# A change to a kernel

A Trainium2 kernel in Tile. Each change is traced through the code before it is run; then its result is given, and at the end why.

## The inputs

From the reference program:

~~~python
D_MODEL = 1024
BATCH = 1
SEQ = 2048
DEPTH = 1
D_MIX = 2 * D_MODEL
M_WIDTH = D_MIX // 2
M_HEADS = 4
M_HD = M_WIDTH // M_HEADS
M_CHUNK = 64
CONV_K = 4
A_WIDTH = D_MIX - M_WIDTH
A_HEADS = 8
A_VHD = A_WIDTH // A_HEADS
A_QKD = A_VHD // 2
Q_BLOCK = 128
N_BUCKETS = 32
MAX_DIST = 128
EPS = 1e-6
SPLIT_SIZES = (M_WIDTH, M_WIDTH, M_WIDTH, M_WIDTH, M_WIDTH, M_HEADS, M_HEADS,
               A_WIDTH, A_WIDTH, A_WIDTH, A_WIDTH)
D_IN = 5 * M_WIDTH + 2 * M_HEADS + 4 * A_WIDTH
kernel_name = "hymba_mlstm_diffattn_hybrid"
_drawn_inputs = setup_inputs
def setup_inputs(seed: int = 0) -> dict:
    key = jax.random.key(seed)
    ks = jax.random.split(key, 20)
    f32 = jnp.float32
    nrm = lambda k, s: jax.random.normal(k, s, f32)
    return {
        "x": nrm(ks[0], (BATCH, SEQ, D_MODEL)),
        "c": nrm(ks[1], (BATCH, D_MODEL)),
        "norm_w": 1.0 + 0.02 * nrm(ks[2], (DEPTH, D_MODEL)),
        "w_ada": 0.3 * D_MODEL ** -0.5 * nrm(ks[3], (DEPTH, D_MODEL, 3 * D_MODEL)),
        "b_ada": 0.01 * nrm(ks[4], (DEPTH, 3 * D_MODEL)),
        "w_in": D_MODEL ** -0.5 * nrm(ks[5], (DEPTH, D_MODEL, D_IN)),
        "b_i": 0.1 * nrm(ks[6], (DEPTH, M_HEADS)),
        "b_f": jnp.linspace(3.0, 6.0, M_HEADS, dtype=f32)[None, :] + 0.1 * nrm(ks[7], (DEPTH, M_HEADS)),
        "conv_q_w": CONV_K ** -0.5 * nrm(ks[8], (DEPTH, CONV_K, M_WIDTH)),
        "conv_k_w": CONV_K ** -0.5 * nrm(ks[9], (DEPTH, CONV_K, M_WIDTH)),
        "m_norm_w": 1.0 + 0.02 * nrm(ks[10], (DEPTH, M_WIDTH)),
        "lambda_q1": 0.1 * nrm(ks[11], (DEPTH, A_QKD)),
        "lambda_k1": 0.1 * nrm(ks[12], (DEPTH, A_QKD)),
        "lambda_q2": 0.1 * nrm(ks[13], (DEPTH, A_QKD)),
        "lambda_k2": 0.1 * nrm(ks[14], (DEPTH, A_QKD)),
        "a_norm_w": 1.0 + 0.02 * nrm(ks[15], (DEPTH, A_VHD)),
        "rel_bias": 0.5 * nrm(ks[16], (N_BUCKETS, A_HEADS)),
        "w_out": D_MIX ** -0.5 * nrm(ks[17], (DEPTH, D_MIX, D_MODEL)),
        "final_norm_w": 1.0 + 0.02 * nrm(ks[18], (D_MODEL,)),
    }
def setup_inputs(seed=0):
    import zlib
    import numpy as np
    out = dict(_drawn_inputs(seed))
    spreads = {}
    factors = {'norm_w': 8.0,
     'b_ada': 8.0,
     'b_i': 200.0,
     'b_f': 2.739,
     'conv_q_w': 4.28,
     'conv_k_w': 4.174,
     'm_norm_w': 150.683,
     'lambda_q1': 6.966,
     'lambda_k1': 8.0,
     'lambda_q2': 8.0,
     'lambda_k2': 8.0,
     'a_norm_w': 120.134,
     'rel_bias': 5.043,
     'final_norm_w': 25.344}
    for name, (base, spread) in spreads.items():
        noise = np.random.default_rng([zlib.crc32(name.encode()), seed]).standard_normal(out[name].shape)
        drawn = base * np.exp(spread * noise) if base else spread * noise
        out[name] = __import__('jax').numpy.asarray(drawn.astype(out[name].dtype))
    for name, factor in factors.items():
        out[name] = (out[name] * factor).astype(out[name].dtype)
    return out
~~~

## The kernel

This version passes the check below. Parts that the changes do not touch are left out, as marked.

~~~python
import heapq
import numpy as np
import concourse.bass as bass
import concourse.tile as tile
from concourse import mybir
F32 = mybir.dt.float32
F32R = mybir.dt.float32r
AF = mybir.ActivationFunctionType
ALU = mybir.AluOpType
AX = mybir.AxisListType
PSUM = bass.MemoryType.PSUM
DRAM = bass.MemoryType.DRAM
P = 128
S = 2048
D = 1024
NT = S // P
KT = D // P
MH = 4
MD = 256
AH = 8
EPS = 1e-6
BIG = 1e30
C_MQ, C_MK, C_MV, C_MO, C_MZ, C_MI = 0, 1024, 2048, 3072, 4096, 5120
C_AQ = 5128
C_AK, C_AV, C_AZ = C_AQ + 1024, C_AQ + 2048, C_AQ + 3072
def bucket_table():
# ... lines 27 to 30 left out
    b = np.where(n < 16, n, large)
    t = np.zeros((33, 384), np.float32)
    for xx in range(383):
        nn = 255 - xx
        if nn >= 0:
            t[b[nn], xx] = 1.0
        else:
            t[32, xx] = 1.0
    t[32, 383] = 1.0
    return t
NR = 36864
NF = 14888
ATT = 16384
W0 = 28672
MST = 8192
SML = 10272
RAW = 11296
TMP = 13344
def shaped(a, shape):
    if len(shape) == 2:
        return a.rearrange("p (a b) -> p a b", a=shape[0])
    if len(shape) == 3:
        return a.rearrange("p (a b c) -> p a b c", a=shape[0], b=shape[1])
    return a
class Lane:
    def __init__(self, prog, name):
        self.prog, self.name = prog, name
    def __getattr__(self, method):
        def note(*args, **kwargs):
            self.prog.note(self.name, method, args, kwargs)
        return note
class Program:
    LANES = ("tensor", "vector", "scalar", "gpsimd", "sync")
    CELL = {"SB": 32, "PSUM": 512, "DRAM": 512}
    SELF = {"tensor": 0.0, "vector": 130.0, "scalar": 150.0, "gpsimd": 130.0, "sync": 0.0}
    CROSS = {"tensor": 420.0, "vector": 180.0, "scalar": 200.0, "gpsimd": 180.0, "sync": 100.0}
    def __init__(self):
        self.ops = []
        self.wrote, self.read = {}, {}
        self.hold = None
        for n in self.LANES:
            setattr(self, n, Lane(self, n))
# ... lines 73 to 100 left out
    def width(ap):
        n = 1
        for d in ap.shape[1:]:
            n *= d
        return n
# ... lines 106 to 156 left out
        ops = self.ops
# ... lines 158 to 203 left out
    def issue(self, nc):
        for k in self.order():
            lane, method, args, kwargs = self.ops[k][:4]
            getattr(getattr(nc, lane), method)(*args, **kwargs)
class K:
    def __init__(self, tc, ins, out):
        self.tc = tc
        self.nc = Program()
        self.i = ins
        self.out = out
    def r(self, off, shape):
        return shaped(self.ar[:, off:off + int(np.prod(shape))], shape)
    def f(self, off, shape, dt=F32, parts=P):
        a = self.af[0:parts, off:off + int(np.prod(shape))]
        return shaped(a if dt is F32 else a.bitcast(dt), shape)
    def split(self, hi, lo, src, scale=1.0, lo_eng=None):
        nc = self.nc
        nc.scalar.activation(hi, src, AF.Copy, scale=scale)
        hf = hi.bitcast(F32)
        if scale == 1.0:
            (lo_eng or nc.vector).tensor_tensor(lo, src, hf, op=ALU.subtract)
        else:
            nc.vector.scalar_tensor_tensor(lo, src, scale, hf, op0=ALU.mult, op1=ALU.subtract)
    def build(self):
        tc, nc = self.tc, self.nc
        with tc.tile_pool(name="cst", bufs=1) as cst, \
             tc.tile_pool(name="ps", bufs=1, space=PSUM) as ps, \
             tc.tile_pool(name="dr", bufs=1, space=DRAM) as dr, \
# ... lines 232 to 234 left out
            self.ar = cst.tile([P, NR], F32R, name="ar")
            self.af = cst.tile([P, NF], F32, name="af")
            self.banks()
            self.constants()
            self.columns()
            self.load_x(0)
            for g in range(4):
                self.adaln(g)
                at = len(nc.ops) - 1
                self.make_h(0, (2 * g, 2 * g + 1))
            nc.hold = at
            self.load_x(1)
            self.make_h(1)
            self.spill_h(0)
            self.spill_h(1)
            self.phase_a(0)
            self.gate_rows(0)
            self.late_constants()
            self.bias_tiles()
            self.out_gate()
            self.load_x(2)
            self.load_x(3)
            self.make_h(2)
            self.make_h(3)
            self.spill_h(2)
            self.spill_h(3)
            self.attention(0)
            self.phase_a(1)
            self.gate_rows(1)
            self.gates()
            self.attention(1)
            self.phase_m(0)
            self.phase_m(1)
            self.mlstm()
            self.out_proj()
            nc.issue(tc.nc)
    def scratch(self):
        dr = self.dr
        def d(name, shape):
            return dr.tile(shape, F32, name=name)
        self.dQ = [d(f"dQ{h}", [2, P, S]) for h in range(AH)]
# ... lines 276 to 282 left out
        self.dG = [d(f"dG{t}", [P, 8, 512]) for t in range(4)]
        self.dH = [d(f"dH{t}", [2, P, KT, 512]) for t in range(4)]
        self.dC = [d(f"dC{t}", [P, 8, 512]) for t in range(4)]
        self.dB = d("dB", [P, D])
        self.dT = [d(f"dT{h}", [P * 513]) for h in range(AH)]
        self.dM = d("dM", [64, P])
    def banks(self):
        ps = self.ps
        self.ring = {
            "S": [ps.tile([P, 1024], F32, name=f"ps_S{j}") for j in range(2)],
            "tr": [ps.tile([P, 512], F32, name="ps_tr")],
            "pv": [ps.tile([P, 512], F32, name="ps_pv")],
            "pj": [ps.tile([P, 512], F32, name=f"ps_pj{j}") for j in range(2)],
        }
        self.ring["mm"] = [t[:, j * 512:(j + 1) * 512] for t in self.ring["S"] for j in range(2)]
        self.ring["hh"] = self.ring["mm"] + self.ring["tr"] + self.ring["pv"]
        self.turn = {t: 0 for t in self.ring}
    def psum(self, tag, name=None):
        r = self.ring[tag]
        self.turn[tag] += 1
        return r[self.turn[tag] % len(r)]
    def constants(self):
        nc, cst = self.nc, self.cst
        from concourse.masks import make_identity
        self.ident = cst.tile([P, P], F32, name="ident")
        make_identity(self.tc.nc, self.ident)
        self.ones = cst.tile([P, P], F32, name="ones")
        nc.gpsimd.memset(self.ones, 1.0)
        self.half = cst.tile([P, 8], F32, name="half")
        nc.gpsimd.memset(self.half, -0.5)
        self.tri = cst.tile([P, P], F32, name="tri")
        nc.gpsimd.affine_select(self.tri, self.ones, pattern=[[1, P]], compare_op=ALU.is_ge,
                                fill=0.0, base=0, channel_multiplier=-1)
        self.hst = cst.tile([P, 3, NT], F32, name="hst")
        self.halo = cst.tile([P, 16, 3], F32, name="halo")
        nc.gpsimd.memset(self.halo, 0.0)
    def late_constants(self):
        nc, cst = self.nc, self.cst
        cw = self.cols[:, 104:168]
        nc.vector.tensor_scalar(cw[:, 0:32], cw[:, 0:32], 1.0 / 64.0, None, op0=ALU.mult)
        self.cw = cw.rearrange("p (j k c) -> p j k c", j=2, k=4)
        self.mnw = self.cols[:, 96:104]
        nc.vector.tensor_scalar(self.mnw, self.mnw, 0.25, None, op0=ALU.mult)
        self.anw = self.cols[:, 168:169]
        nc.vector.tensor_scalar(self.anw, self.anw, 0.4, None, op0=ALU.mult)
        self.bif = cst.tile([P, 8], F32, name="bif")
        nc.sync.dma_start(out=self.bif[:, 0:4], in_=self.i["b_i"][0:1, :].to_broadcast([P, 4]))
        nc.sync.dma_start(out=self.bif[:, 4:8], in_=self.i["b_f"][0:1, :].to_broadcast([P, 4]))
        lq = self.f(MST, [4, 64])
        for j, nm in enumerate(("lambda_q1", "lambda_k1", "lambda_q2", "lambda_k2")):
            nc.sync.dma_start(out=lq[:, j, :], in_=self.i[nm][0:1, :].to_broadcast([P, 64]))
        lt = self.f(MST + 256, [2, 64])
        ls = cst.tile([P, 2], F32, name="ls")
        self.nlam = cst.tile([P, 1], F32, name="nlam")
        for j in range(2):
            nc.vector.tensor_tensor(lt[:, j, :], lq[:, 2 * j, :], lq[:, 2 * j + 1, :], op=ALU.mult)
        nc.vector.tensor_reduce(ls, lt, axis=AX.X, op=ALU.add)
        nc.scalar.activation(ls, ls, AF.Exp)
        nc.vector.tensor_tensor(self.nlam, ls[:, 1:2], ls[:, 0:1], op=ALU.subtract)
        nc.vector.tensor_scalar(self.nlam, self.nlam, -0.2, None, op0=ALU.add)
    def rsqrt(self, dst, src, scale, n, tmp):
        nc = self.nc
        nc.vector.tensor_scalar(tmp, src, scale, EPS, op0=ALU.mult, op1=ALU.add)
        nc.gpsimd.tensor_tensor(dst, tmp, self.half[:, :n], op=ALU.pow)
    def ht(self, slot, lo):
        return self.r(slot * 8192 + lo * 4096, [KT, 512])
    def wring(self, lo):
        return self.r(W0 + lo * 3072, [KT, 3 * P])
    def columns(self):
        nc, cst = self.nc, self.cst
        self.cols = cst.tile([P, 169], F32, name="cols")
        i = self.i
        sets = (((0, i["c"][0]), (32, i["b_ada"][0, 0:2048]), (64, i["norm_w"][0]), (96, i["m_norm_w"][0])),
                ((0, i["conv_q_w"][0].rearrange("k c -> (k c)")), (32, i["conv_k_w"][0].rearrange("k c -> (k c)")),
                 (64, i["a_norm_w"][0])))
        for n, (vecs, parts) in enumerate(zip(sets, (104, 65))):
            rows = self.f(RAW + n * P, [P], parts=parts)
            if n == 0:
                nc.gpsimd.memset(rows, 0.0)
            for at, src in vecs:
                nc.sync.dma_start(out=rows[at:at + src.shape[0] // P, :], in_=src.rearrange("(k p) -> k p", p=P))
            pt = self.psum("pj")
            nc.tensor.transpose(pt[:, 0:parts], rows, self.ident[0:parts, 0:parts])
            nc.vector.tensor_copy(self.cols[:, 104 * n:104 * n + parts], pt[:, 0:parts])
        c8 = self.cols[:, 0:8]
        th = cst.tile([P, KT], F32, name="cth")
        nc.scalar.activation(th, c8, AF.Tanh, scale=0.5)
        self.sc = cst.tile([P, KT], F32, name="sc")
        nc.vector.scalar_tensor_tensor(self.sc, th, 1.0, c8, op0=ALU.add, op1=ALU.mult)
        nc.vector.tensor_scalar(self.sc, self.sc, 0.5, None, op0=ALU.mult)
        self.shift = cst.tile([P, KT], F32, name="shift")
        self.gsc = cst.tile([P, KT], F32, name="gsc")
    def adaln(self, g):
        nc = self.nc
        acc = self.f(SML + 512 * (g % 2), [2, 256])
        for s in range(2):
            slab = self.f((0, 2048, MST)[(2 * g + s) % 3], [4, 2, 256])
            rows = self.i["w_ada"][0, s * 512:(s + 1) * 512, :]
            for q in range(2):
# ... lines 382 to 384 left out
            for j in range(4):
                k = 4 * s + j
                if k == 0:
                    nc.vector.tensor_scalar(acc, slab[:, j], self.sc[:, 0:1], None, op0=ALU.mult)
                else:
                    nc.vector.scalar_tensor_tensor(acc, slab[:, j], self.sc[:, k:k + 1], acc,
                                                   op0=ALU.mult, op1=ALU.add)
        pm = self.psum("pj")
        ks = slice(2 * g, 2 * g + 2)
        for q, dst in ((1, self.gsc), (0, self.shift)):
            for j in range(2):
                nc.tensor.matmul(pm[:, 2 * q + j:2 * q + j + 1], acc[:, q, j * P:(j + 1) * P], self.ones[:, 0:1],
                                 start=True, stop=True)
            nc.vector.tensor_tensor(dst[:, ks], pm[:, 2 * q:2 * q + 2],
                                    self.cols[:, 32 + 8 * q + 2 * g:34 + 8 * q + 2 * g], op=ALU.add)
        nc.vector.scalar_tensor_tensor(self.gsc[:, ks], self.gsc[:, ks], 1.0,
                                       self.cols[:, 64 + 2 * g:66 + 2 * g], op0=ALU.add, op1=ALU.mult)
    def load_x(self, tg):
        nc = self.nc
        x = self.i["x"][0]
        junk = self.f(TMP, [1024]) if tg else self.ring["S"][0]
        ss, tmp, rr = (self.hst[:, q, 4 * tg:4 * tg + 4] for q in range(3))
        for j in range(4):
            t = tg * 4 + j
            xt = self.f(4096 * (1 - tg % 2) + 1024 * j, [1024])
            nc.sync.dma_start(out=xt, in_=x[t * P:(t + 1) * P, :])
            nc.scalar.activation(junk, xt, AF.Square, accum_out=ss[:, j:j + 1])
            self.rsqrt(rr[:, j:j + 1], ss[:, j:j + 1], 1.0 / D, 1, tmp[:, j:j + 1])
            nc.vector.tensor_scalar(xt, xt, rr[:, j:j + 1], None, op0=ALU.mult)
    def make_h(self, tg, ks=range(KT)):
        nc = self.nc
        ybuf = [self.f((TMP if tg == 0 else MST) + 512 * j, [512]) for j in range(3)]
        xt = [self.f(4096 * (1 - tg % 2) + 1024 * j, [1024]) for j in range(4)]
        for k in ks:
            pt = self.psum("hh" if tg == 0 else "pj")
            for j in range(4):
                nc.tensor.transpose(pt[:, j * P:(j + 1) * P], xt[j][:, k * P:(k + 1) * P], self.ident)
            y = ybuf[k % 3]
            nc.scalar.activation(y, pt, AF.Identity, bias=self.shift[:, k:k + 1], scale=self.gsc[:, k:k + 1])
            hi = self.ht(tg % 2, 0)[:, k, :]
            if tg == 0:
                nc.scalar.activation(hi, y, AF.Copy)
            else:
                nc.vector.tensor_copy(hi, y)
            eng = nc.vector if k % 2 and tg else nc.gpsimd
            eng.tensor_tensor(self.ht(tg % 2, 1)[:, k, :], y, hi.bitcast(F32), op=ALU.subtract)
    def spill_h(self, tg):
        for lo in range(2):
            self.nc.sync.dma_start(out=self.dH[tg][lo], in_=self.ht(tg % 2, lo).bitcast(F32))
    def load_h(self, half):
        for tg in (2 * half, 2 * half + 1):
            for lo in range(2):
                self.nc.sync.dma_start(out=self.ht(tg % 2, lo).bitcast(F32), in_=self.dH[tg][lo])
    def out_gate(self):
        nc = self.nc
        ga, gb = self.f(4096, [1024]), self.f(5120, [1024])
        for k in range(KT):
            slab = self.f(6144 + 1024 * (k % 2), [1024])
            nc.sync.dma_start(out=slab, in_=self.i["w_ada"][0, k * P:(k + 1) * P, 2048:3072])
            if k == 0:
                nc.vector.tensor_scalar(ga, slab, self.sc[:, 0:1], None, op0=ALU.mult)
            else:
                nc.vector.scalar_tensor_tensor(ga, slab, self.sc[:, k:k + 1], ga, op0=ALU.mult, op1=ALU.add)
        nc.sync.dma_start(out=gb, in_=self.i["b_ada"][0:1, 2048:3072].to_broadcast([P, 1024]))
        for n in range(2):
            pg = self.psum("pv")
            cs = slice(n * 512, (n + 1) * 512)
            nc.tensor.matmul(pg, self.ones, ga[:, cs], start=True, stop=True)
            nc.vector.tensor_tensor(gb[:, cs], pg, gb[:, cs], op=ALU.add)
        nc.sync.dma_start(out=self.dB, in_=gb)
    def gate_rows(self, half):
        nc, cst = self.nc, self.cst
        G = self.r(34816, [KT, 16])
        if half == 0:
            gw = self.f(TMP + 1024, [KT, 8])
            nc.sync.dma_start(out=gw, in_=self.i["w_in"][0, :, C_MI:C_MI + 8].rearrange("(k p) c -> p k c", p=P))
            nc.vector.tensor_copy(G[:, :, 0:8], gw)
            nc.vector.tensor_tensor(G[:, :, 8:16], gw, G[:, :, 0:8].bitcast(F32), op=ALU.subtract)
            self.pre = cst.tile([P, NT, 8], F32, name="pre")
        gr = self.f(TMP, [1024], parts=16)
        for tg in range(2):
            pg = self.psum("tr")
            n = 0
            for k in range(KT):
                for lo in range(2):
                    nc.tensor.matmul(pg[0:16, :], G[:, k, :], self.ht(tg, lo)[:, k, :],
                                     start=(n == 0), stop=(n == 15))
                    n += 1
            nc.vector.tensor_copy(gr[:, tg * 512:(tg + 1) * 512], pg[0:16, :])
        pt = self.psum("tr")
        ptv = pt[:, 0:128].rearrange("p (c g) -> p c g", g=16)
        for c in range(8):
            nc.tensor.transpose(ptv[:, c, :], gr[:, c * P:(c + 1) * P], self.ident[0:16, 0:16])
        pre = self.pre[:, 8 * half:8 * half + 8, :]
        nc.vector.tensor_copy(pre, ptv[:, :, 8:16])
        nc.vector.tensor_tensor(pre, ptv[:, :, 0:8], pre, op=ALU.add)
    def gates(self):
        nc, cst = self.nc, self.cst
        ao = TMP
        def tmp_(n, parts=P):
            nonlocal ao
            a = self.f(ao, [n], parts=parts)
            ao += n
            return a
        pre = self.pre
        nc.vector.tensor_tensor(pre, pre, self.bif.unsqueeze(1).to_broadcast([P, NT, 8]), op=ALU.add)
        def t64(name):
            return cst.tile([P, 64], F32, name=name)
# ... lines 493 to 520 left out
        bl = cst.tile([64, 1], F32, name="bl")
# ... lines 522 to 534 left out
        nc.vector.tensor_tensor(rows[:, 3, :], rows[:, 0, :], rows[:, 2, :], op=ALU.max)
        p2 = self.psum("tr", "ps_r2")
        nc.tensor.transpose(p2[0:64, 0:1], rows[:, 2, :], self.ident[0:1, 0:1])
        mp = cst.tile([64, 1], F32, name="mp")
        nc.vector.tensor_copy(mp, p2[0:64, 0:1])
        nc.vector.tensor_scalar(cm, cm, mp, None, op0=ALU.max)
        nc.sync.dma_start(out=self.dM, in_=cm)
        p3 = self.psum("pv", "ps_r3")
        nc.tensor.transpose(p3[:, 0:64], cm, self.ident[0:64, 0:64])
        nc.tensor.matmul(p3[:, 64:192], self.ones[0:1, :], rows[:, 2:4, :], start=True, stop=True)
        mall = tmp_(192)
        nc.vector.tensor_copy(mall, p3[:, 0:192])
        self.g_u = u
        self.g_iw, self.g_fl, self.g_ws, self.g_dc = (t64(f"ge{j}") for j in range(4))
        M, mprev, ML = mall[:, 0:64], mall[:, 64:128], mall[:, 128:192]
        nc.vector.tensor_tensor(self.g_iw, mprev, M, op=ALU.subtract)
        nc.vector.tensor_tensor(self.g_fl, b, M, op=ALU.add)
        nc.vector.tensor_tensor(self.g_ws, u, ML, op=ALU.subtract)
        nc.vector.tensor_tensor(self.g_dc, mprev, ML, op=ALU.subtract)
        nc.scalar.activation(self.g_iw, self.g_iw, AF.Exp)
        nc.scalar.activation(self.g_fl, self.g_fl, AF.Exp, scale=-1.0)
        nc.scalar.activation(self.g_ws, self.g_ws, AF.Exp)
        nc.scalar.activation(self.g_dc, self.g_dc, AF.Exp)
    def load_w(self, c0, slot, ncol=P):
        nc = self.nc
        w = self.i["w_in"][0]
        for j in range(ncol // P):
            raw = self.f(RAW + (self.nw % 2) * 1024, [KT, P])
            self.nw += 1
            cs = slice((slot + j) * P, (slot + j + 1) * P)
            hi, lo = self.wring(0)[:, :, cs], self.wring(1)[:, :, cs]
            hold, nc.hold = nc.hold, (nc.hold if self.nw > 2 else None)
            nc.sync.dma_start(out=raw, in_=w[:, c0 + j * P:c0 + (j + 1) * P].rearrange("(k p) c -> p k c", p=P))
            nc.hold = hold
            nc.scalar.activation(hi, raw, AF.Copy)
            nc.gpsimd.tensor_tensor(lo, raw, hi.bitcast(F32), op=ALU.subtract)
        cs = slice(slot * P, slot * P + ncol)
        return self.wring(0)[:, :, cs], self.wring(1)[:, :, cs]
    def proj_c(self, w, slot, name):
        nc = self.nc
        hi, lo = w
        pj = self.psum("pj", name)
        h0, h1 = self.ht(slot, 0), self.ht(slot, 1)
        for k in range(KT):
            nc.tensor.matmul(pj, hi[:, k, :], h0[:, k, :], start=(k == 0), stop=False)
            nc.tensor.matmul(pj, hi[:, k, :], h1[:, k, :], start=False, stop=False)
            nc.tensor.matmul(pj, lo[:, k, :], h0[:, k, :], start=False, stop=(k == KT - 1))
        return pj
    def proj_t(self, w, slot, j2, name):
        nc = self.nc
        hi, lo = w
        pj = self.psum("pj", name)
        h0, h1 = self.ht(slot, 0), self.ht(slot, 1)
        for j in range(2):
            ts = slice((2 * j2 + j) * P, (2 * j2 + j + 1) * P)
            o = pj[:, j * 256:(j + 1) * 256]
            for k in range(KT):
                nc.tensor.matmul(o, h0[:, k, ts], hi[:, k, :], start=(k == 0), stop=False)
                nc.tensor.matmul(o, h0[:, k, ts], lo[:, k, :], start=False, stop=False)
                nc.tensor.matmul(o, h1[:, k, ts], hi[:, k, :], start=False, stop=(k == KT - 1))
        return pj
    def phase_a(self, half):
        nc = self.nc
        if half == 0:
            self.nw, self.wa, self.wc = 0, 0, 2
        tgs = (2 * half, 2 * half + 1)
        st = 0
        def stage():
            nonlocal st
            st += 1
            o = MST + (st % 2) * 1024
            return self.f(o, [512], F32R), self.f(o + 512, [512], F32R)
        def head_qk(c0, slot, dst, scale, nm):
            w = self.load_w(c0, slot)
            for tg in tgs:
                pj = self.proj_c(w, tg % 2, f"ps_a{nm}_{tg}")
                hi, lo = stage()
                self.split(hi, lo, pj, scale)
                ts = slice(tg * 512, (tg + 1) * 512)
                nc.sync.dma_start(out=dst[0][:, ts], in_=hi.bitcast(F32))
                nc.sync.dma_start(out=dst[1][:, ts], in_=lo.bitcast(F32))
        def head_z(h, slot):
            w = self.load_w(C_AZ + P * h, slot)
            for tg in tgs:
                pj = self.proj_c(w, tg % 2, f"ps_az{h}_{tg}")
                hi, lo = stage()
                th, zg = hi.bitcast(F32), lo.bitcast(F32)
                nc.scalar.activation(th, pj, AF.Tanh, scale=0.5)
                nc.vector.scalar_tensor_tensor(zg, th, 1.0, pj, op0=ALU.add, op1=ALU.mult)
                nc.sync.dma_start(out=self.dZ[h][:, tg * 512:(tg + 1) * 512], in_=zg)
        a, c = self.wa, self.wc
        for pr in range(AH // 2):
            h0 = 2 * pr
            head_qk(C_AQ + P * h0, c, self.dQ[h0], -0.125, f"q{h0}")
            head_qk(C_AQ + P * (h0 + 1), a, self.dQ[h0 + 1], -0.125, f"q{h0 + 1}")
            head_qk(C_AK + P * h0, 1, self.dK[h0], 1.0, f"k{h0}")
            head_qk(C_AK + P * (h0 + 1), c, self.dK[h0 + 1], 1.0, f"k{h0 + 1}")
            w = self.load_w(C_AV + 256 * pr, min(a, 1), 256)
            for tg in tgs:
                for j2 in range(2):
                    pj = self.proj_t(w, tg % 2, j2, f"ps_av{pr}_{tg}_{j2}")
                    hi, lo = stage()
                    self.split(hi, lo, pj)
                    t0 = tg * 512 + j2 * 256
                    for s, buf in ((0, hi), (1, lo)):
                        bv = buf.bitcast(F32).rearrange("p (j h e) -> p j h e", j=2, h=2)
                        for hh in range(2):
                            nc.sync.dma_start(
                                out=self.dV[h0 + hh][s][t0:t0 + 256, :].rearrange("(j p) e -> p j e", p=P),
                                in_=bv[:, :, hh, :])
            head_z(h0, c)
            head_z(h0 + 1, 1)
            a, c = c, a
        self.wa, self.wc = a, c
    def bias_tiles(self):
        nc, cst = self.nc, self.cst
        rb = cst.tile([33, AH], F32, name="rb")
        nc.gpsimd.memset(rb, BIG)
        rl = cst.tile([32, AH], F32, name="rl")
        nc.sync.dma_start(out=rb[0:32, :], in_=self.i["rel_bias"])
        nc.sync.dma_start(out=rl, in_=self.i["rel_bias"][31:32, :].to_broadcast([32, AH]))
        nc.vector.tensor_tensor(rb[0:32, :], rl, rb[0:32, :], op=ALU.subtract)
        tb = self.f(SML, [384], parts=33)
        nc.sync.dma_start(out=tb, in_=self.i["bucket_table"])
        lh = self.f(SML + 384, [P], parts=33)
        sb = self.f(SML + 512, [384])
        for h in range(AH):
            nc.vector.tensor_scalar(lh, self.ones[0:33, :], rb[:, h:h + 1], None, op0=ALU.mult)
            pb = self.psum("tr", f"ps_T{h}")
            nc.tensor.matmul(pb[:, 0:384], lh, tb, start=True, stop=True)
            nc.vector.tensor_copy(sb, pb[:, 0:384])
            dst = self.dT[h].rearrange("(p c) -> p c", c=513)[:, 0:384]
            nc.sync.dma_start(out=dst, in_=sb)
    def attention(self, half):
        nc, cst = self.nc, self.cst
        ke_ = S // 2 * (half + 1)
        Kt = self.r(ATT, [2, S])
        Vt = self.r(ATT + 4096, [2, NT, P])
        qbuf = [self.r(ATT + 8192 + 1024 * j, [2, 2, 256]) for j in range(2)]
        wbuf = [(self.r(o, [512]), self.r(o + 512, [512]))
                for o in (ATT + 10240, ATT + 11264, 34944, 35968)[:3]]
        en = ke_
        ebuf = [self.f(en * j, [en]) for j in range(4)]
        T = self.f(SML, [256])
        zt = self.f(SML + 256, [256])
        sqb = self.f(SML + 512, [256])
        dgb = sqb
        c_ = self.f(SML + 768, [256])
        NS = 4
        if half == 0:
            self.nwb = 0
            self.at_small = (
                [cst.tile([P, 4], F32, name=f"mn{j}") for j in range(NS)],
                [cst.tile([P, 1], F32, name=f"nm{j}") for j in range(NS)],
                [cst.tile([P, 2, 2], F32, name=f"Z{j}") for j in range(NS)],
                [cst.tile([P, 2], F32, name=f"rZ{j}") for j in range(NS)],
                [cst.tile([P, 6], F32, name=f"ss{j}") for j in range(2)])
        mnt, nmt, Zt, rt, sst = self.at_small
        ne = 0
        nm_i = 0
        for h in range(AH):
            for m in range(2):
                for s in range(2):
                    nc.sync.dma_start(out=Kt[s * 64:(s + 1) * 64, m, 0:ke_].bitcast(F32),
                                      in_=self.dK[h][s][m * 64:(m + 1) * 64, 0:ke_])
            for s in range(2):
                nc.sync.dma_start(out=Vt[:, s, 0:ke_ // P].bitcast(F32),
                                  in_=self.dV[h][s][0:ke_, :].rearrange("(t p) e -> p t e", p=P))
            nc.sync.dma_start(out=T, in_=self.dT[h][127:127 + P * 512].rearrange("(p c) -> p c", c=512)[:, 0:256])
            for pi in range(4 * half, 4 * half + 4):
                q0 = pi * 256
                Qt = qbuf[pi % 2]
                for m in range(2):
                    for r in range(2):
# ... lines 709 to 713 left out
                for bq in range(2):
# ... lines 715 to 722 left out
                    Z = Zt[sid]
# ... lines 724 to 765 left out
                    w.append(e[0])
                pv = self.psum("pv", f"ps_o{h}_{pi}")
                o = pv[:, 0:256]
                for g in range(pi + 1):
                    last = g == pi
                    tr = self.psum("tr", f"ps_w{h}_{pi}_{g}")
                    blocks = [(2 * g, 0), (2 * g, 1)] + ([] if last else [(2 * g + 1, 0)]) + [(2 * g + 1, 1)]
                    for n, (kb, bq) in enumerate(blocks):
                        nc.tensor.transpose(tr[:, n * P:(n + 1) * P], w[bq][:, kb * P:(kb + 1) * P], self.ident)
                    nn = len(blocks) * P
                    hi, lo = wbuf[self.nwb % 3]
                    self.nwb += 1
                    nc.scalar.activation(hi[:, 0:nn], tr[:, 0:nn], AF.Copy)
                    nc.vector.tensor_tensor(lo[:, 0:nn], tr[:, 0:nn], hi[:, 0:nn].bitcast(F32), op=ALU.subtract)
                    for kk in range(2):
                        kb = 2 * g + kk
                        cs = slice(kk * 256, nn) if kk else slice(0, 256)
                        oo = o[:, 128:256] if (last and kk) else o
                        nc.tensor.matmul(oo, Vt[:, 0, kb, :], hi[:, cs], start=(g == 0 and kk == 0), stop=False)
                        nc.tensor.matmul(oo, Vt[:, 0, kb, :], lo[:, cs], start=False, stop=False)
                        nc.tensor.matmul(oo, Vt[:, 1, kb, :], hi[:, cs], start=False, stop=(last and kk == 1))
                nc.scalar.activation(sqb, o, AF.Square)
                ps = self.psum("tr", f"ps_ss{h}_{pi}")
                for bq in range(2):
                    nc.tensor.matmul(ps[:, bq:bq + 1], sqb[:, bq * P:(bq + 1) * P], self.ones[:, 0:1],
                                     start=True, stop=True)
                s6 = sst[pi % 2]
                self.rsqrt(s6[:, 2:4], ps[:, 0:2], 1.0 / P, 2, s6[:, 0:2])
                for bq in range(2):
                    nc.gpsimd.tensor_scalar(dgb[:, bq * P:(bq + 1) * P], self.ident, s6[:, 2 + bq:3 + bq], 1.0,
                                            op0=ALU.mult, op1=ALU.mult)
                nc.vector.scalar_tensor_tensor(c_, o, self.anw, zt, op0=ALU.mult, op1=ALU.mult)
                nc.tensor.matmul(pv[:, 256:512], self.ones, dgb, start=True, stop=True)
                nc.vector.tensor_tensor(c_, pv[:, 256:512], c_, op=ALU.mult)
                nc.sync.dma_start(out=self.dA[pi // 2][:, h, (pi % 2) * 256:(pi % 2 + 1) * 256], in_=c_)
    def phase_m(self, half):
        nc = self.nc
        bufs = [(self.f(MST + 1040 * j, [515]), self.f(MST + 1040 * j + 516, [512])) for j in range(2)]
        nb = 0
        def stage():
            nonlocal nb
            nb += 1
            return bufs[nb % 2]
        def conv(qk, hm, sub, slot):
            ct = 2 * hm + sub
            dst = self.dMK if qk else self.dMQ
            hl = self.halo[:, qk * 8 + ct, :]
            cw = self.cw[:, qk, :, ct:ct + 1]
            w = self.load_w((C_MK if qk else C_MQ) + P * ct, slot)
            for tg in range(2):
                pj = self.proj_c(w, tg, "")
                xin, acc = stage()
                nc.vector.tensor_copy(xin[:, 0:3], hl)
                nc.scalar.activation(xin[:, 3:515], pj, AF.Copy)
                nc.vector.tensor_copy(hl, xin[:, 512:515])
                nc.vector.tensor_scalar(acc, xin[:, 3:515], cw[:, 3], None, op0=ALU.mult)
                for j in (2, 1, 0):
                    nc.vector.scalar_tensor_tensor(acc, xin[:, j:j + 512], cw[:, j], acc,
                                                   op0=ALU.mult, op1=ALU.add)
                th = xin[:, 0:512]
                nc.scalar.activation(th, acc, AF.Tanh, scale=0.5 if qk else 32.0)
                nc.vector.scalar_tensor_tensor(acc, th, 1.0, acc, op0=ALU.add, op1=ALU.mult)
                nc.sync.dma_start(out=dst[2 * half + tg][:, ct, :], in_=acc)
        def value(hm, slot):
            w = self.load_w(C_MV + 256 * hm, slot, 256)
            for tg in range(2):
                for j2 in range(2):
                    pj = self.proj_t(w, tg, j2, "")
                    out = stage()[1]
                    nc.scalar.activation(out, pj, AF.Copy)
                    nc.sync.dma_start(
                        out=self.dMV[2 * half + tg][j2 * 256:(j2 + 1) * 256, hm, :]
                        .rearrange("(j p) e -> p j e", p=P),
                        in_=out.rearrange("p (j e) -> p j e", j=2))
# ... lines 840 to 865 left out
    def mlstm(self):
        nc, cst = self.nc, self.cst
        o = 0
        def alloc(*shape):
            nonlocal o
            a = self.f(o, list(shape))
            o += int(np.prod(shape))
            return a
# ... lines 874 to 885 left out
        sm = [cst.tile([P, 8, 4], F32, name=f"sm{j}") for j in range(2)]
        bst = cst.tile([P, 4, 6], F32, name="bst")
        mv = cst.tile([P, 4, 2], F32, name="mvt")
        for c in range(NT):
# ... lines 890 to 941 left out
            den = num[:, :, 256]
            nc.vector.tensor_scalar(s[:, 0], den, -1.0, None, op0=ALU.mult)
            nc.vector.tensor_tensor(s[:, 0], den, s[:, 0], op=ALU.max)
            nc.vector.tensor_tensor(s[:, 0], s[:, 0], self.g_fl[:, 4 * c:4 * c + 4], op=ALU.max)
# ... lines 946 to 950 left out
            for h in range(MH):
                nc.vector.tensor_scalar(hn, num[:, h, 0:256], mv[:, h, 0:1], s[:, 6, h:h + 1],
                                        op0=ALU.subtract, op1=ALU.mult)
                pH = self.psum("mm")
                for dt in range(2):
                    nc.tensor.transpose(pH[:, dt * P:(dt + 1) * P], hn[:, dt * P:(dt + 1) * P], self.ident)
                for dt in range(2):
                    j = 2 * h + dt
                    nc.vector.scalar_tensor_tensor(gT[:, j, :], pH[:, dt * P:(dt + 1) * P],
                                                   self.mnw[:, j:j + 1], gT[:, j, :], op0=ALU.mult, op1=ALU.mult)
            nc.sync.dma_start(out=self.dC[g][:, :, cs], in_=gT)
    def out_proj(self):
        nc, cst = self.nc, self.cst
        gb = self.f(6944, [1024])
        stg = [self.f(o, [1024]) for o in (SML, MST, MST + 1024)]
        cat_f = [self.f(MST, [8, P]), self.f(MST + 1024, [8, P])]
        xt = self.f(RAW, [1024])
        fnw = self.f(RAW + 1024, [1024])
        junk = self.f(SML, [1024])
        ch, cl = self.r(32768, [16, P]), self.r(34816, [16, P])
        def wo(k, lo):
            return self.r(((k + 8) % 16) * 2048 + lo * 1024, [1024])
        nc.sync.dma_start(out=gb, in_=self.dB)
        nc.sync.dma_start(out=fnw, in_=self.i["final_norm_w"].rearrange("(o d) -> o d", o=1).to_broadcast([P, 1024]))
        for k in range(16):
            raw = stg[0 if k < 6 else k % 3]
            nc.sync.dma_start(out=raw, in_=self.i["w_out"][0, k * P:(k + 1) * P, :])
            nc.vector.tensor_tensor(raw, raw, gb, op=ALU.mult)
            nc.scalar.activation(wo(k, 0), raw, AF.Copy)
            nc.vector.tensor_tensor(wo(k, 1), raw, wo(k, 0).bitcast(F32), op=ALU.subtract)
        fs = [cst.tile([P, 3], F32, name=f"fs{j}") for j in range(2)]
        for c in range(NT):
            g, cs = c // 4, slice((c % 4) * P, (c % 4 + 1) * P)
            for m, src in ((0, self.dC), (1, self.dA)):
                nc.sync.dma_start(out=cat_f[m], in_=src[g][:, :, cs])
                for q in range(2):
                    fs_, rs = slice(4 * q, 4 * q + 4), slice(8 * m + 4 * q, 8 * m + 4 * q + 4)
                    nc.scalar.activation(ch[:, rs, :], cat_f[m][:, fs_, :], AF.Copy)
                    nc.gpsimd.tensor_tensor(cl[:, rs, :], cat_f[m][:, fs_, :], ch[:, rs, :].bitcast(F32),
                                            op=ALU.subtract)
            nc.sync.dma_start(out=xt, in_=self.i["x"][0, c * P:(c + 1) * P, :])
            for n in range(2):
                ns = slice(n * 512, (n + 1) * 512)
                po = self.psum("pj")
                for k in range(16):
                    nc.tensor.matmul(po, ch[:, k, :], wo(k, 0)[:, ns], start=(k == 0), stop=False)
                    nc.tensor.matmul(po, ch[:, k, :], wo(k, 1)[:, ns], start=False, stop=False)
                    nc.tensor.matmul(po, cl[:, k, :], wo(k, 0)[:, ns], start=False, stop=(k == 15))
                nc.vector.tensor_tensor(xt[:, ns], po, xt[:, ns], op=ALU.add)
            f = fs[c % 2]
            nc.scalar.activation(junk, xt, AF.Square, accum_out=f[:, 0:1])
            self.rsqrt(f[:, 2:3], f[:, 0:1], 1.0 / D, 1, f[:, 1:2])
            nc.vector.scalar_tensor_tensor(xt, xt, f[:, 2:3], fnw, op0=ALU.mult, op1=ALU.mult)
            nc.sync.dma_start(out=self.out[c * P:(c + 1) * P, :], in_=xt)
_INS = ["x", "c", "norm_w", "w_ada", "b_ada", "w_in", "b_i", "b_f", "conv_q_w", "conv_k_w",
        "m_norm_w", "lambda_q1", "lambda_k1", "lambda_q2", "lambda_k2", "a_norm_w",
        "rel_bias", "w_out", "final_norm_w"]
def kernel(**inputs):
# ... lines 1009 to 1014 left out
    for name, a in given.items():
        arrays[f"in_{name}_dram"] = a
        aps[name] = nc.dram_tensor(f"in_{name}_dram", a.shape, mybir.dt.from_np(a.dtype),
                                   kind="ExternalInput").ap()
    out = nc.dram_tensor("out_0_dram", (S, D), F32, kind="ExternalOutput").ap()
# ... lines 1020 to 1024 left out
~~~

## The check

Each version is built for the chip and then run in the instruction-level simulator with its race detector on. The run must end, and the outputs must be finite and agree with the reference within bounds. A version can fail by a data race, a semaphore race, a deadlock, NaN or inf, wrong values, a read of memory that it has not written, or a refusal by the build. The simulator fills memory that was never written with NaN and refuses most reads of bytes that still belong to an earlier tile. Tile gives a tile its slot at its first write; tiles of one tag take their slots in the order in which the code first writes them, while other ready work may be reordered; a deadlock over slots is found when the kernel is built.

## Change 1, to the kernel above

~~~diff
--- before.py
+++ after.py
@@ -40,7 +40,9 @@
     return t
 NR = 36864
 NF = 14888
-ATT = 16384
+HT = (0, 8192, 16384, 0)
+KV = 8192
+ATT = 24576
 W0 = 28672
 MST = 8192
 SML = 10272
@@ -245,21 +247,19 @@
             nc.hold = at
             self.load_x(1)
             self.make_h(1)
-            self.spill_h(0)
-            self.spill_h(1)
-            self.phase_a(0)
-            self.gate_rows(0)
-            self.late_constants()
-            self.bias_tiles()
-            self.out_gate()
-            self.load_x(2)
-            self.load_x(3)
-            self.make_h(2)
+            nc.hold = None
+            self.hs = HT[0:2]
+            mid = iter((lambda: (self.late_constants(), self.bias_tiles(), self.spill_h(0, 0)),
+                        lambda: (self.out_gate(), self.gate_rows(0), self.spill_h(0, 1)),
+                        lambda: (self.load_x(2), self.make_h(2), self.load_x(3), self.spill_h(1, 0)),
+                        lambda: self.spill_h(1, 1)))
+            self.phase_a(0, mid)
             self.make_h(3)
-            self.spill_h(2)
-            self.spill_h(3)
+            self.hs = HT[2:4]
             self.attention(0)
             self.phase_a(1)
+            for q in range(4):
+                self.spill_h(2 + q // 2, q % 2)
             self.gate_rows(1)
             self.gates()
             self.attention(1)
@@ -345,7 +345,7 @@
         nc.vector.tensor_scalar(tmp, src, scale, EPS, op0=ALU.mult, op1=ALU.add)
         nc.gpsimd.tensor_tensor(dst, tmp, self.half[:, :n], op=ALU.pow)
     def ht(self, slot, lo):
-        return self.r(slot * 8192 + lo * 4096, [KT, 512])
+        return self.r(self.hs[slot] + lo * 4096, [KT, 512])
     def wring(self, lo):
         return self.r(W0 + lo * 3072, [KT, 3 * P])
     def columns(self):
@@ -406,31 +406,32 @@
         ss, tmp, rr = (self.hst[:, q, 4 * tg:4 * tg + 4] for q in range(3))
         for j in range(4):
             t = tg * 4 + j
-            xt = self.f(4096 * (1 - tg % 2) + 1024 * j, [1024])
+            xt = self.f((0 if tg == 1 else 4096) + 1024 * j, [1024])
             nc.sync.dma_start(out=xt, in_=x[t * P:(t + 1) * P, :])
             nc.scalar.activation(junk, xt, AF.Square, accum_out=ss[:, j:j + 1])
             self.rsqrt(rr[:, j:j + 1], ss[:, j:j + 1], 1.0 / D, 1, tmp[:, j:j + 1])
             nc.vector.tensor_scalar(xt, xt, rr[:, j:j + 1], None, op0=ALU.mult)
     def make_h(self, tg, ks=range(KT)):
         nc = self.nc
-        ybuf = [self.f((TMP if tg == 0 else MST) + 512 * j, [512]) for j in range(3)]
-        xt = [self.f(4096 * (1 - tg % 2) + 1024 * j, [1024]) for j in range(4)]
+        ybuf = [self.f((TMP if tg < 2 else 0) + 512 * j, [512]) for j in range(3)]
+        xt = [self.f((0 if tg == 1 else 4096) + 1024 * j, [1024]) for j in range(4)]
         for k in ks:
-            pt = self.psum("hh" if tg == 0 else "pj")
+            pt = self.psum("hh")
             for j in range(4):
                 nc.tensor.transpose(pt[:, j * P:(j + 1) * P], xt[j][:, k * P:(k + 1) * P], self.ident)
             y = ybuf[k % 3]
             nc.scalar.activation(y, pt, AF.Identity, bias=self.shift[:, k:k + 1], scale=self.gsc[:, k:k + 1])
-            hi = self.ht(tg % 2, 0)[:, k, :]
-            if tg == 0:
+            hi, lo = (self.r(HT[tg] + 4096 * j, [KT, 512])[:, k, :] for j in range(2))
+            if tg == 0 and k < 6:
                 nc.scalar.activation(hi, y, AF.Copy)
             else:
                 nc.vector.tensor_copy(hi, y)
-            eng = nc.vector if k % 2 and tg else nc.gpsimd
-            eng.tensor_tensor(self.ht(tg % 2, 1)[:, k, :], y, hi.bitcast(F32), op=ALU.subtract)
-    def spill_h(self, tg):
-        for lo in range(2):
-            self.nc.sync.dma_start(out=self.dH[tg][lo], in_=self.ht(tg % 2, lo).bitcast(F32))
+            eng = nc.vector if k % 2 and (tg or k > 5) else nc.gpsimd
+            eng.tensor_tensor(lo, y, hi.bitcast(F32), op=ALU.subtract)
+    def spill_h(self, tg, lo):
+        src = self.r(HT[tg] + 4096 * lo, [KT, 512]).bitcast(F32)
+        for q in range(0, KT, 2):
+            self.nc.sync.dma_start(out=self.dH[tg][lo][:, q:q + 2, :], in_=src[:, q:q + 2, :])
     def load_h(self, half):
         for tg in (2 * half, 2 * half + 1):
             for lo in range(2):
@@ -563,7 +564,7 @@
             self.nw += 1
             cs = slice((slot + j) * P, (slot + j + 1) * P)
             hi, lo = self.wring(0)[:, :, cs], self.wring(1)[:, :, cs]
-            hold, nc.hold = nc.hold, (nc.hold if self.nw > 2 else None)
+            hold, nc.hold = nc.hold, None
             nc.sync.dma_start(out=raw, in_=w[:, c0 + j * P:c0 + (j + 1) * P].rearrange("(k p) c -> p k c", p=P))
             nc.hold = hold
             nc.scalar.activation(hi, raw, AF.Copy)
@@ -593,7 +594,7 @@
                 nc.tensor.matmul(o, h0[:, k, ts], lo[:, k, :], start=False, stop=False)
                 nc.tensor.matmul(o, h1[:, k, ts], hi[:, k, :], start=False, stop=(k == KT - 1))
         return pj
-    def phase_a(self, half):
+    def phase_a(self, half, mid=iter(())):
         nc = self.nc
         if half == 0:
             self.nw, self.wa, self.wc = 0, 0, 2
@@ -645,6 +646,11 @@
             head_z(h0, c)
             head_z(h0 + 1, 1)
             a, c = c, a
+            for step in mid:
+                nc.hold = len(nc.ops) - 1
+                step()
+                nc.hold = None
+                break
         self.wa, self.wc = a, c
     def bias_tiles(self):
         nc, cst = self.nc, self.cst
@@ -668,17 +674,21 @@
     def attention(self, half):
         nc, cst = self.nc, self.cst
         ke_ = S // 2 * (half + 1)
-        Kt = self.r(ATT, [2, S])
-        Vt = self.r(ATT + 4096, [2, NT, P])
-        qbuf = [self.r(ATT + 8192 + 1024 * j, [2, 2, 256]) for j in range(2)]
+        Kt = self.r(KV, [2, S])
+        Vt = self.r(KV + 4096, [2, NT, P])
+        qbuf = [self.r(ATT + 1024 * j, [2, 2, 256]) for j in range(2)]
         wbuf = [(self.r(o, [512]), self.r(o + 512, [512]))
-                for o in (ATT + 10240, ATT + 11264, 34944, 35968)[:3]]
+                for o in (ATT + 2048, ATT + 3072, 34944)]
         en = ke_
         ebuf = [self.f(en * j, [en]) for j in range(4)]
         T = self.f(SML, [256])
         zt = self.f(SML + 256, [256])
         sqb = self.f(SML + 512, [256])
-        dgb = sqb
+        dg = self.r(35968, [2, 2, P])
+        ones = self.r(36480, [P])
+        rhl = self.r(36608, [2, 2])
+        if half == 0:
+            nc.vector.tensor_copy(ones, self.ones)
         c_ = self.f(SML + 768, [256])
         NS = 4
         if half == 0:
@@ -791,11 +801,16 @@
                                      start=True, stop=True)
                 s6 = sst[pi % 2]
                 self.rsqrt(s6[:, 2:4], ps[:, 0:2], 1.0 / P, 2, s6[:, 0:2])
-                for bq in range(2):
-                    nc.gpsimd.tensor_scalar(dgb[:, bq * P:(bq + 1) * P], self.ident, s6[:, 2 + bq:3 + bq], 1.0,
-                                            op0=ALU.mult, op1=ALU.mult)
+                nc.vector.tensor_copy(rhl[:, 0, :], s6[:, 2:4])
+                nc.vector.tensor_tensor(rhl[:, 1, :], s6[:, 2:4], rhl[:, 0, :].bitcast(F32), op=ALU.subtract)
+                for lo in range(2):
+                    for bq in range(2):
+                        (nc.vector if lo else nc.gpsimd).tensor_scalar(
+                            dg[:, lo, bq, :], self.ident, rhl[:, lo, bq:bq + 1].bitcast(F32), 1.0,
+                            op0=ALU.mult, op1=ALU.mult)
                 nc.vector.scalar_tensor_tensor(c_, o, self.anw, zt, op0=ALU.mult, op1=ALU.mult)
-                nc.tensor.matmul(pv[:, 256:512], self.ones, dgb, start=True, stop=True)
+                for lo in range(2):
+                    nc.tensor.matmul(pv[:, 256:512], ones, dg[:, lo], start=(lo == 0), stop=(lo == 1))
                 nc.vector.tensor_tensor(c_, pv[:, 256:512], c_, op=ALU.mult)
                 nc.sync.dma_start(out=self.dA[pi // 2][:, h, (pi % 2) * 256:(pi % 2 + 1) * 256], in_=c_)
     def phase_m(self, half):
@@ -969,7 +984,7 @@
         junk = self.f(SML, [1024])
         ch, cl = self.r(32768, [16, P]), self.r(34816, [16, P])
         def wo(k, lo):
-            return self.r(((k + 8) % 16) * 2048 + lo * 1024, [1024])
+            return self.r((4, 5, 6, 7, 12, 13, 0, 1, 2, 3, 8, 9, 10, 11, 14, 15)[k] * 2048 + lo * 1024, [1024])
         nc.sync.dma_start(out=gb, in_=self.dB)
         nc.sync.dma_start(out=fnw, in_=self.i["final_norm_w"].rearrange("(o d) -> o d", o=1).to_broadcast([P, 1024]))
         for k in range(16):
~~~

### Trace

1. The diff, hunk by hunk.
- Constants: `HT = (0, 8192, 16384, 0)`, `KV = 8192`, and `ATT` moves from 16384 to 24576.
- `build`: `nc.hold` is cleared after `make_h(1)`. `late_constants`, `bias_tiles`, `out_gate`, `gate_rows(0)`, `load_x(2/3)`, `make_h(2)` and the half-0 spills move into `phase_a(0)` through `mid`. The half-1 spills follow `phase_a(1)`.
- `ht`: the base comes from `self.hs`.
- `load_x`/`make_h`: x of group 3 goes to 4096, y buffers go to TMP or 0, PSUM tag is "hh" for all groups, and the engine split changes.
- `spill_h`: takes `lo`, with four DMAs of two k-rows each.
- `load_w`: its load ignores `hold`.
- `phase_a`: one `mid` step per head pair.
- `attention`: new K and V offsets; new `dg`, `ones`, `rhl`; the broadcast matmul becomes two F32R matmuls.
- `out_proj`: new `wo` slot order.

2. Map of `ar` (NR = 36864). Group h tiles: 0..8192, 8192..16384, 16384..24576, and group 3 again at 0..8192. Kt is 8192..12288 and Vt 12288..16384. The two qbufs are 24576..26624. The wbufs are 26624..27648, 27648..28672 and 34944..35968. The weight ring is 28672 + 6144 = 34816, G is 34816..34944. `dg` is 35968..36480, `ones` 36480..36608, `rhl` 36608..36612. All lie below 36864 and the attention operands are mutually disjoint. No tile is added to `cst`, so space does not grow.

3. Does any `ht` call precede `self.hs`? `make_h` and `spill_h` now address `HT[tg]` directly, so the early `make_h(0, ...)` and `make_h(1)` do not need it. `self.hs = HT[0:2]` stands before `phase_a(0, mid)`, the first user of `ht`. Closed.

4. `mid` by hand. `for step in mid:` takes one lambda and breaks; an iterator keeps its position. After pr = 0: `late_constants`, `bias_tiles`, spill (0,0). After pr = 1: `out_gate`, `gate_rows(0)`, spill (0,1). After pr = 2: `load_x(2)`, `make_h(2)`, `load_x(3)`, spill (1,0). After pr = 3: spill (1,1). All four run. In `phase_a(1)` the default iterator is empty. `nc.hold` names an operation already noted, so it cannot point forward; the code that interprets it is left out.

5. Is h of group 0 or 1 lost before its last use? `make_h(3)` overwrites 0..8192 after `phase_a(0)`, `gate_rows(0)` and both group-0 spills. Attention(0) loads K and V over 8192..16384 after both group-1 spills. `make_h(2)` fills 16384..24576, which no half-0 work uses. Program order is right; the dependence bookkeeping of `note` is partly left out, but these are the same kinds of views it tracks elsewhere, and Tile adds semaphores for the order issued.

6. Half 1. `self.hs = HT[2:4]` = (16384, 0). `phase_a(1)` uses `tg % 2`: group 2 reads 16384 and group 3 reads 0. `gate_rows(1)` calls `self.ht(0/1, lo)` and gets the same. Attention(0) touches neither range: 8192..16384, 24576..28672 and 34944 upward only. The spills of groups 2 and 3 come before any reload. `load_h` writes through `ht`, and `proj_c(w, tg, "")` reads through `ht` with the same slot, so bases agree. The call to `load_h` lies in omitted `phase_m` lines.

7. `spill_h` covers q = 0, 2, 4, 6, with `[:, q:q + 2, :]` on both [P, 8, 512] sides. All eight rows of `dH[tg][lo]` are written.

8. Map of `af`. x of group 0 is 4096..8192, group 1 is 0..4096, groups 2 and 3 are 4096..8192. Could `load_x(3)` destroy group 2's x? It comes after `make_h(2)`. x of group 3 then waits until `make_h(3)`; the pr = 3 work uses MST (8192..10240) and RAW (11296..13344) only, so it survives. y of groups 2 and 3 is 0..1536, free of x. y for groups 0 and 1 ends at 13344 + 1536 = 14880, under 14888.

9. Scratch of the moved functions. `late_constants` uses MST..MST+384, which are stage buffers, but the stages' outputs are already sent in program order, and the next pair writes them later. `bias_tiles` ends at SML+896, below RAW. `out_gate` uses 4096..8192 before `load_x(2)`. `gate_rows` uses TMP..TMP+1088, and `load_x` reuses TMP as `junk` afterwards. The scaled columns are 96:104 and 104:169; `adaln` reads 32:72 and has finished, and `make_h` reads `shift` and `gsc`. No value changes early.

10. PSUM. "hh" cycles over four S halves, `tr` and `pv`; each is one 2 KiB bank and a [P, 512] transpose target. Phase A accumulates in `pj`, so a transpose for group 2 cannot open a group inside those banks. `gate_rows` finishes its `tr` groups before `make_h(2)` in program order.

11. The new broadcast. `rhl[:, 0]` receives the rounded rsqrt, and `rhl[:, 1]` the remainder; `s6` is written just before by `self.rsqrt`. `dg[:, lo, bq]` is identity times `rhl[:, lo, bq]`, and the four writes fill all 512 columns. The scalar is a [P, 1] F32 bitcast. GpSimd touches only SBUF there, which the Trainium skill's PSUM page requires. Both operands are written as F32R. `ones` has exact 1.0, copied in attention(0); nothing printed writes 36480..36608 before attention(1) ends.

12. Is the matmul shape legal? `dg[:, lo]` is [P, 2, 128] into 256 columns; `gates` already passes `rows[:, 2:4, :]` into `p3[:, 64:192]`, the same form.

13. Accumulation. `start=(lo == 0)` on `pv[:, 256:512]` clears the written bits of the whole bank. The Trainium skill's PSUM page says data is kept, and the `o` group has ended with `stop`, so `o` stays readable. The lo = 1 matmul adds to bits set by lo = 0. `c_` reads `o` before the matmuls in code order, and the bank is one 512-element cell, so no read meets a write. The sum is hi + lo, as accurate as the split used elsewhere.

14. Single `dg`, `rhl` and `sqb`: the next pi writes them after this pi's reads in program order. The loop variable `lo` is overwritten by an integer, but `hi, lo = wbuf[...]` rebinds it before its next printed use. Omitted attention lines cannot be judged.

15. `wo` order lists 4, 5, 6, 7, 12, 13, 0, 1, 2, 3, 8, 9, 10, 11, 14, 15: sixteen distinct slots ending at 32768, where `ch` begins. The first six sit in the K/V and q/w areas, free after attention(1). Writer and reader call the same `wo`.

16. Weighing. No fault was found. The riskiest access is the K/V load over group 1's h tiles, closed by spills (1,0) and (1,1) and all projections being noted before `attention(0)`. The remaining doubt is omitted code that might use `ATT` or a fixed `ar` offset. The forecast is a pass.

Verdict before the run: it passes the check (chance of passing: 88 in 100).

### Result

The version passed the check.

## Why change 1 passed

A near version produced NaN or inf:

~~~text
NonfiniteError: dt.float32@ge1_186_set:[[64, 128], [1, 64]]_acted has 31 nonfinite elements, 0.37841796875%
~~~

From that version to this one:

~~~diff
--- before.py
+++ after.py
@@ -414,5 +414,5 @@
     def make_h(self, tg, ks=range(KT)):
         nc = self.nc
-        ybuf = [self.f((TMP if tg == 0 else 0) + 512 * j, [512]) for j in range(3)]
+        ybuf = [self.f((TMP if tg < 2 else 0) + 512 * j, [512]) for j in range(3)]
         xt = [self.f((0 if tg == 1 else 4096) + 1024 * j, [1024]) for j in range(4)]
         for k in ks:
@@ -685,5 +685,9 @@
         zt = self.f(SML + 256, [256])
         sqb = self.f(SML + 512, [256])
-        dgb = sqb
+        dg = self.r(35968, [2, 2, P])
+        ones = self.r(36480, [P])
+        rhl = self.r(36608, [2, 2])
+        if half == 0:
+            nc.vector.tensor_copy(ones, self.ones)
         c_ = self.f(SML + 768, [256])
         NS = 4
@@ -798,9 +802,14 @@
                 s6 = sst[pi % 2]
                 self.rsqrt(s6[:, 2:4], ps[:, 0:2], 1.0 / P, 2, s6[:, 0:2])
-                for bq in range(2):
-                    nc.gpsimd.tensor_scalar(dgb[:, bq * P:(bq + 1) * P], self.ident, s6[:, 2 + bq:3 + bq], 1.0,
-                                            op0=ALU.mult, op1=ALU.mult)
+                nc.vector.tensor_copy(rhl[:, 0, :], s6[:, 2:4])
+                nc.vector.tensor_tensor(rhl[:, 1, :], s6[:, 2:4], rhl[:, 0, :].bitcast(F32), op=ALU.subtract)
+                for lo in range(2):
+                    for bq in range(2):
+                        (nc.vector if lo else nc.gpsimd).tensor_scalar(
+                            dg[:, lo, bq, :], self.ident, rhl[:, lo, bq:bq + 1].bitcast(F32), 1.0,
+                            op0=ALU.mult, op1=ALU.mult)
                 nc.vector.scalar_tensor_tensor(c_, o, self.anw, zt, op0=ALU.mult, op1=ALU.mult)
-                nc.tensor.matmul(pv[:, 256:512], self.ones, dgb, start=True, stop=True)
+                for lo in range(2):
+                    nc.tensor.matmul(pv[:, 256:512], ones, dg[:, lo], start=(lo == 0), stop=(lo == 1))
                 nc.vector.tensor_tensor(c_, pv[:, 256:512], c_, op=ALU.mult)
                 nc.sync.dma_start(out=self.dA[pi // 2][:, h, (pi % 2) * 256:(pi % 2 + 1) * 256], in_=c_)
~~~

The easiest place to break was the scratch of `make_h(1)`. Group 1's x lies at 0..4096 of `af`, and `ybuf` must lie elsewhere because each y is written while later k still transpose `xt`. `(TMP if tg < 2 else 0)` puts group 1's y at 13344..14880. For groups 2 and 3, x is at 4096..8192, so y at 0..1536 is clear.

The near version had `TMP if tg == 0 else 0`. For group 1, y at k = 0 then filled 0..512, which is `xt[0]` columns 0..512, still needed at k = 1, 2 and 3. At k = 1 it filled columns 512..1024, and at k = 2 columns 0..512 of `xt[1]`. Later transposes took already scaled y as x, so h of group 1 was corrupted and could be scaled again.

The message names `ge1`, which is `self.g_fl`, with 31 of 64 × 128 = 8192 elements nonfinite. It comes from h through `gate_rows`, `pre` and `gates`; the last step is likely the overflow of `AF.Exp` with `scale=-1.0`. The `dg` lines feed only `dA`, which the gates do not read.

The deciding rule comes from the code: ordering accesses cannot save a value overwritten, in program order, before its last read.

On a chip. No chip run of this version is shown, and a pass in the simulator leaves that open.

The trace in hindsight. The forecast was right. Step 8 decided it: it gives group 1's x as 0..4096 and its y as ending at 14880, which are disjoint; it did not say that this separation was the fragile one, and step 16 named the K/V load instead.

Step 9 is false in "The scaled columns are 96:104 and 104:169": the code scales 96:104, 104:136 and 168:169. It is also false in "`adaln` reads 32:72": with g = 0 to 3 the reads are 32:48 and 64:72. Neither affects its conclusion.

Steps 4, 5, 6 and 14 met left-out lines of `note`, `order`, `phase_m` and `attention`; the pass settles those doubts for the simulator only.

To carry over. When scratch for a loop is moved into a shared arena, compare its range, for each value of the group argument, with the inputs that the loop still reads on later trips.
